# A change to a kernel

A Trainium2 kernel in Tile. Each change is traced through the code before it is run; then its result is given, and at the end why.

## The inputs

From the reference program:

~~~python
D_MODEL = 1024
BATCH = 1
SEQ = 512
DEPTH = 1
CHUNK = 64
HGRN_WIDTH = D_MODEL // 2
CONV_WIDTH = D_MODEL - HGRN_WIDTH
HGRN_EXPAND = 128
HGRN_HEADS = HGRN_WIDTH // HGRN_EXPAND
HGRN_HEAD_V = HGRN_WIDTH // HGRN_HEADS
CONV_KERNEL = 31
IN_COLS = 4 * HGRN_WIDTH + 2 * CONV_WIDTH
N_EXPERTS = 16
N_EXPERT_GROUPS = 4
EXPERTS_PER_GROUP = N_EXPERTS // N_EXPERT_GROUPS
TOP_K = 2
D_EXPERT = D_MODEL // 2
ALPHA = (2 * DEPTH) ** 0.25
BETA = (8 * DEPTH) ** -0.25
EPS = 1e-5
kernel_name = "hybrid_hgrn2_conformer_conv_grouped_moe_deepnorm"
_first_inputs = setup_inputs
_narrow_inputs = setup_inputs
~~~

The reference program's inputs, by name, type and shape:

~~~text
x: float32 [1, 512, 1024]
c: float32 [1, 1024]
ada_w: float32 [1, 1024, 6144]
ada_b: float32 [1, 6144]
w_in: float32 [1, 1024, 3072]
b_in: float32 [1, 3072]
hgrn_lb: float32 [1, 512]
hgrn_norm_w: float32 [1, 128]
conv_w: float32 [1, 31, 512]
conv_b: float32 [1, 512]
conv_ln_g: float32 [1, 512]
conv_ln_b: float32 [1, 512]
w_out: float32 [1, 1024, 1024]
b_out: float32 [1, 1024]
ln1_g: float32 [1, 1024]
ln1_b: float32 [1, 1024]
router_w: float32 [1024, 16]
router_bias: float32 [16]
w_gate: float32 [1, 16, 1024, 512]
w_up: float32 [1, 16, 1024, 512]
w_down: float32 [1, 16, 512, 1024]
ln2_g: float32 [1, 1024]
ln2_b: float32 [1, 1024]
~~~

## The kernel

This version passes the check below. Parts that the changes do not touch are left out, as marked.

~~~python
import math
from contextlib import ExitStack
from types import SimpleNamespace
import concourse.bass as bass
import concourse.tile as tile
from concourse import mybir
F32 = mybir.dt.float32
F32R = mybir.dt.float32r
F16 = mybir.dt.float16
BF16 = mybir.dt.bfloat16
I32 = mybir.dt.int32
AF = mybir.ActivationFunctionType
OP = mybir.AluOpType
AX = mybir.AxisListType
ET = mybir.EngineType
PSUM = bass.MemoryType.PSUM
T = 512
D = 1024
# ... lines 19 to 46 left out
class Static:
    def __init__(self, flat):
        at = [0]
        def take(n):
            at[0] += n
            return flat[:, at[0] - n:at[0]]
        def chh(t):
            return t.rearrange("p (c h r) -> p c h r", c=4, h=2)
        self.XS, self.XT, self.HB, self.SL = take(512), chh(take(512)), take(256), take(256)
        self.hT, self.o, self.XG = take(256), [take(512) for _ in range(3)], [take(512) for _ in range(2)]
        self.oh, self.iota, self.lo = take(512), take(512).bitcast(I32), take(1024)
        self.row, self.lw = take(1), take(1)
        self.m = [take(4) for _ in range(4)]
# ... lines 60 to 65 left out
class Router:
    def __init__(self, nc, K, work):
        self.nc, self.K, self.work = nc, K, work
# ... lines 69 to 71 left out
    def choose(self, bank):
        nc, K, work = self.nc, self.K, self.work
# ... lines 74 to 76 left out
        v.tensor_tensor(sb, K.sg, K.rbias[:, None, :].to_broadcast([128, 4, 16]), op=OP.add)
# ... lines 78 to 91 left out
        v.tensor_tensor(eq, gs, gm[:, :, None].to_broadcast([128, 4, 4]), op=OP.is_equal)
        v.tensor_tensor(eq, eq, K.gcode[:, None, :].to_broadcast([128, 4, 4]), op=OP.mult)
        v.tensor_reduce(gm, eq, axis=AX.X, op=OP.max)
        v.tensor_tensor(eq, eq, gm[:, :, None].to_broadcast([128, 4, 4]), op=OP.is_equal)
        sel = self.sel = work.tile([128, 4, 16], BF16)
        v.scalar_tensor_tensor(sel.rearrange("p t (g e) -> p (t g) e", e=4), rank.rearrange("p (a e) -> p a e", e=4), 2.0,
                               eq.rearrange("p t g -> p (t g)")[:, :, None].to_broadcast([128, 16, 4]),
# ... lines 99 to 101 left out
        nc.tensor.matmul(pos, K.tri, sel, start=True, stop=False, skip_group_check=True)
        for t in range(3):
            nc.tensor.matmul(pos[:, t + 1:, :], K.onesb, sel[:, t:t + 1, :].to_broadcast([128, 3 - t, 16]),
                             start=False, stop=t == 2, skip_group_check=True)
        for t in range(4):
            nc.tensor.matmul(pc[:, 64:80], K.onesb, sel[:, t, :], start=t == 0, stop=t == 3, skip_group_check=True)
        for t in range(4):
            nc.tensor.matmul(pc[:16, 80:81], sel[:, t, :], K.onesb[:, :1], start=t == 0, stop=t == 3, skip_group_check=True)
# ... lines 110 to 113 left out
    def first_rows(self, bank, bank2, rows):
        nc, K, work = self.nc, self.K, self.work
# ... lines 116 to 118 left out
        oh = work.tile([128, 4, 64])
        for t in range(4):
            v.tensor_scalar(oh[:, t, :], K.iota65[:, 1:65], m[:, t:t + 1], None, op0=OP.is_equal)
        p = bank()
        def product(ts):
            for t in ts:
                for hf in range(2):
                    pe.matmul(p[64 * hf:64 * hf + 64, :], oh[:, t, :], rows[t][:, hf * 512:hf * 512 + 512],
# ... lines 127 to 131 left out
        s.activation(xr, p, AF.Copy)
        pt = bank2()
        for c in range(4):
            pe.transpose(pt[:, c * 128:(c + 1) * 128], xr[:, c * 128:(c + 1) * 128], K.ident)
        self.hot()
        modulate(v, K, K.st.XT0, pt.rearrange("p (c h r) -> p c h r", c=4, h=2))
    def order(self, bank):
        nc, K, work = self.nc, self.K, self.work
# ... lines 140 to 144 left out
        v.tensor_scalar(key, cnt, K.keymc, K.keyac, op0=OP.mult, op1=OP.add)
        v.tensor_tensor(row, row, K.keya, op=OP.add)
# ... lines 147 to 149 left out
        oh = work.tile([16, 16])
        v.tensor_scalar(oh, K.seq, rank[:, 0:1], None, op0=OP.is_equal)
        v.tensor_tensor(row, oh, K.placei, op=OP.mult)
# ... lines 153 to 155 left out
        v.tensor_scalar(dg, K.ident[:16, :16], place, None, op0=OP.mult)
        ps = bank()
        nc.tensor.matmul(ps[0:16, 0:16], K.onesb[:16, :16], dg, start=True, stop=True, skip_group_check=True)
# ... lines 159 to 166 left out
        before = work.tile([16, 16], BF16)
        v.scalar_tensor_tensor(before, ps[0:16, 0:16], place, nb.to_broadcast([16, 16]), op0=OP.is_gt, op1=OP.mult)
        nc.tensor.matmul(ps[:, 64:80], K.onesb[:16, :], before, start=True, stop=True, skip_group_check=True)
        nbb = work.tile([16, 1], BF16)
        v.tensor_copy(nbb, nb)
        nc.tensor.matmul(ps[0:1, 48:49], nbb, K.onesb[:16, 0:1], start=True, stop=True, skip_group_check=True)
        nc.tensor.matmul(ps[0:16, 80:81], before, K.onesb[:16, 0:1], start=True, stop=True, skip_group_check=True)
        for i, c in enumerate((rows, K.eidc, cnt)):
            nc.tensor.matmul(ps[0:1, 96 + 16 * i:112 + 16 * i], c, oh, start=True, stop=True, skip_group_check=True)
# ... lines 176 to 181 left out
    def small(self, bank):
        nc, K, work = self.nc, self.K, self.work
# ... lines 184 to 190 left out
        nc.tensor.matmul(ps[0:1, 0:32], K.onesb[:16, 0:1], at, start=True, stop=True, skip_group_check=True)
        v.tensor_copy(K.cnt[:, 64:96], ps[0:1, 0:32])
    def places(self):
        nc, K, work = self.nc, self.K, self.work
        v = nc.vector
        base = self.base[:, None, :].to_broadcast([128, 4, 16])
# ... lines 197 to 204 left out
        v.tensor_tensor(s1, code, hi[:, :, None].to_broadcast([128, 4, 16]), op=OP.is_equal)
        v.tensor_tensor(sels[:, 0].rearrange("p (t e) -> p t e", t=4), self.sel, s1, op=OP.subtract)
        both = work.tile([128, 2, 64])
        v.tensor_tensor(both, sels, at[:, None, :].to_broadcast([128, 2, 64]), op=OP.mult)
        slot = work.tile([128, 8])
        v.tensor_reduce(slot, both.rearrange("p k (t e) -> p (k t) e", t=4), axis=AX.X, op=OP.add)
        si, li = (work.tile([128, 8], I32) for _ in range(2))
        lo, col = (work.tile([128, 8]) for _ in range(2))
        v.tensor_copy(si, slot)
        v.tensor_scalar(li, si, 63, None, op0=OP.bitwise_and)
        v.tensor_copy(lo, li)
        v.tensor_tensor(col, slot, lo, op=OP.subtract)
        v.tensor_scalar(col, col, 64.0, None, op0=OP.subtract)
        return lo, col
    def weights(self):
        K, work, v = self.K, self.work, self.nc.vector
        wv = work.tile([128, 2, 64])
        v.tensor_tensor(wv, self.sels, K.sg.rearrange("p t e -> p (t e)")[:, None, :].to_broadcast([128, 2, 64]), op=OP.mult)
# ... lines 223 to 228 left out
        v.tensor_tensor(r, ws, rec[:, None, :].to_broadcast([128, 2, 4]), op=OP.mult)
        r = r.rearrange("p k t -> p (k t)")
        cut = work.tile([128, 8], BF16)
        for i in range(3):
            v.tensor_copy(cut, r)
            v.tensor_tensor(K.st.parts[:, i], self.oh, cut[:, :, None].to_broadcast([128, 8, 64]), op=OP.mult)
            if i < 2:
                v.tensor_tensor(r, r, cut, op=OP.subtract)
    def hot(self):
        K, work, v = self.K, self.work, self.nc.vector
        lo, col = self.places()
        self.oh, self.toks = (work.tile([128, 8, 64], F16) for _ in range(2))
        v.tensor_tensor(self.oh, K.iota65[:, None, 0:64].to_broadcast([128, 8, 64]), lo[:, :, None].to_broadcast([128, 8, 64]),
                        op=OP.is_equal)
        v.tensor_tensor(self.toks, self.oh, K.tokc[:, :, None].to_broadcast([128, 8, 64]), op=OP.mult)
# ... lines 244 to 246 left out
        nc, K, work = self.nc, self.K, self.work
# ... lines 248 to 254 left out
        v.tensor_scalar(K.idx, pi, K.hm2, None, op0=OP.add)
        v.tensor_scalar(K.idx, K.idx, 1023, None, op0=OP.bitwise_and)
# ... lines 257 to 268 left out
    def weight_tables(self, bank, between):
        nc, K = self.nc, self.K
# ... lines 271 to 280 left out
        for q in range(2):
            nc.tensor.matmul(pb[64 * q:64 * q + 64, 64:96], K.ident[0:64, 0:64], w, start=True, stop=True, skip_group_check=True)
        for q in range(4):
            nc.tensor.matmul(pb[32 * q:32 * q + 32, 128:160], K.ident[0:32, 0:32], w[0:32], start=True, stop=True,
                             skip_group_check=True)
        between(2)
        nc.scalar.activation(K.w64, pb[:, 64:96], AF.Copy)
        nc.scalar.activation(K.w32, pb[:, 128:160], AF.Copy)
def modulate(v, K, xT, pt):
    shape = [128, 4, 2, 64]
    v.tensor_tensor(xT, pt, K.scT[:, :, :, None].to_broadcast(shape), op=OP.mult)
    v.tensor_tensor(xT, xT, K.shT[:, :, :, None].to_broadcast(shape), op=OP.add)
def ident_const(nc, K, C, W):
# ... lines 294 to 296 left out
    K.ident = C.tile([128, 128], F32, name="ident")
    v.tensor_scalar(K.ident, io, 0.0, None, op0=OP.is_equal)
    K.rexp = C.tile([128, 4], F32, name="rexp")
    v.memset(K.rexp, -0.5)
def moe_consts(nc, K, C, W):
# ... lines 302 to 304 left out
    K.tri = C.tile([128, 128], BF16, name="tri")
    v.tensor_scalar(K.tri, io, 0.0, None, op0=OP.is_gt)
    K.onesb = C.tile([128, 128], BF16, name="onesb")
    v.memset(K.onesb, 1.0)
    io2 = W.tile([128, 32], I32, name="io2")
    g.iota(io2, pattern=[[64, 32]], base=0, channel_multiplier=0)
    K.iotab = C.tile([128, 32], F16, name="iotab")
# ... lines 312 to 314 left out
    K.iota65 = C.tile([128, 65], F16, name="iota65")
# ... lines 316 to 318 left out
    K.tokc = C.tile([128, 8], F32, name="tokc")
# ... lines 320 to 322 left out
    K.qm4 = C.tile([128, 1], F32, name="qm4")
    K.hm2 = C.tile([128, 1], F32, name="hm2")
    K.pad32 = C.tile([128, 1], F32, name="pad32")
    K.pad64 = C.tile([128, 1], F32, name="pad64")
# ... lines 327 to 331 left out
    v.tensor_scalar(K.pad32, K.pad32, K.qm4, 2048.0, op0=OP.subtract, op1=OP.add)
    v.tensor_scalar(K.pad64, K.pad64, K.hm2, 1024.0, op0=OP.subtract, op1=OP.add)
    K.gcode = C.tile([128, 4], F32, name="gcode")
# ... lines 335 to 345 left out
    K.keym, K.keya = cs[:, 1, :], cs[:, 2, :]
    K.eidc, K.keymc, K.keyac = cs[:, 3, 0:1], cs[:, 4, 0:1], cs[:, 5, 0:1]
    K.placei = cs[:, 0, :]
    K.seq = C.tile([16, 16], F32, name="seq")
    for i, r in enumerate((*range(16 - NF, 16), *SEQ)):
        v.memset(K.seq[:, i:i + 1], float(r))
    K.sid = C.tile([128, 16], F32, name="sid")
    v.tensor_copy(K.sid, K.ident[:, 0:16])
    for j in range(1, 4):
        v.tensor_tensor(K.sid, K.sid, K.ident[:, 32 * j:32 * j + 16], op=OP.add)
    K.sg = C.tile([128, 4, 16], F32, name="sg")
    K.rbias = C.tile([128, 16], F32, name="rbias")
    K.scT = C.tile([128, 4, 2], F32, name="scT")
    K.shT = C.tile([128, 4, 2], F32, name="shT")
    K.cnt = C.tile([1, 160], I32, name="cnt_i")
def moe_tables(K, C):
    K.idx = C.tile([128, 32], I32, name="idx_i")
    K.dst32 = C.tile([128, 32], I32, name="dst32")
    K.dst64 = C.tile([128, 32], I32, name="dst64")
    K.g2q = C.tile([128, 256], F32, name="g2q")
    K.g2h = C.tile([128, 512], F32, name="g2h")
class Weights:
    def __init__(self, nc, K, wp, X4, w_gate, w_up, w_down):
        self.nc, self.K, self.w = nc, K, (w_gate, w_up, w_down)
        ring = [wp.tile([128, 1024], F32, name=f"wt{i}", bufs=1) for i in range(28)]
        ring = [K.R[:, k * 1024:k * 1024 + 1024] for k in range(8)] + [ring[i] for i in RING] + X4[1:]
        self.ring = ring
    def gu(self, x, k):
        return self.ring[12 * (x % 3) + k]
    def dn(self, x, f):
        return self.ring[12 * (x % 3) + 8 + f]
    def load_gu(self, x, k, wg, wu):
        w = self.gu(x, k).rearrange("p (u n) -> p u n", u=2)
        return [self.nc.sync.dma_start(w[:, u, :], src[k * 128:(k + 1) * 128, :]) for u, src in enumerate((wg, wu))]
    def load_dn(self, x, f, wd):
        return self.nc.sync.dma_start(self.dn(x, f), wd[f * 128:(f + 1) * 128, :])
    def static(self, x):
        wg, wu, wd = (w[x] for w in self.w)
        for k in range(8):
            if x:
                self.load_gu(x, k, wg, wu)
        for f in range(4):
            self.load_dn(x, f, wd)
    def of(self, at):
        return (w[bass.ds(at, 1), :, :].rearrange("o r n -> (o r) n") for w in self.w)
def moe(nc, tc, K, ctx, work, W, n2d, zd, out):
    v, g, s, pe = nc.vector, nc.gpsimd, nc.scalar, nc.tensor
    st = K.st
    z, y, skip = ([W.gu(x, t) for t in range(4)] for x in (16, 17, 15))
    whole, lower, upper = slice(0, D), slice(0, 512), slice(512, D)
    pairs = ctx.enter_context(tc.tile_pool(name="mq", bufs=1, space=PSUM, side="right"))
    pz = [pairs.tile([128, 2, 512], F32, name=f"pz{t}", bufs=1) for t in (2, 3)]
    first = ExitStack()
    psum = first.enter_context(tc.tile_pool(name="mp", bufs=1, space=PSUM, reuse_waits="tile"))
    pg = psum.tile([128, 2, 256], F32, name="pg", bufs=1)
    pt = psum.tile([128, 4, 2, 64], F32, name="pt", bufs=1)
    n2h = n2d.rearrange("t (h c) -> (t h) c", h=2)
    def gather(i, to):
        i = min(i, 31)
        return g.indirect_dma_start(out=to, out_offset=None, in_=n2h,
                                    in_offset=bass.IndirectOffsetOnAxis(ap=K.idx[:, i:i + 1], axis=0))
    def turned_rows():
        for c in range(4):
            i = pe.transpose(pt[:, c], st.XS[:, c * 128:(c + 1) * 128], K.ident)
        return i
    def up(eng, w, xT, n, k):
        m, nt, cw = 32 * n, 4 // n, 128 * n
        h, c = divmod(k, 4)
        w = w.rearrange("p (u n) -> p u n", u=2)
        for j in range(nt):
            i = eng.matmul(pg[m * j:m * j + m, :, 0:cw], xT[:, c, h, 0:m], w[:, :, cw * j:cw * j + cw],
                           start=k == 0, stop=k == 7)
        return i
    def down(eng, x, n):
        m, nt, dw = 32 * n, 4 // n, 256 * n
        for f in range(4):
            j, c = divmod(f, n)
            for q in range(nt):
                i = eng.matmul(po[m * q:m * q + m, 0:dw], st.hT[:, c * 128 + j * m:c * 128 + j * m + m],
                               W.dn(x, f)[:, dw * q:dw * q + dw], start=f == 0, stop=f == 3)
        return i
    todo = {0: (0, 1, 2, 3, 4, 5), 1: (6,), 2: (7,)}
    def between(i):
        for k in todo.get(i, ()):
            up(pe, W.gu(0, k), st.XT0, 2, k)
    bank = lambda: psum.tile([128, 512], F32, name="tbl", bufs=2)
    with tc.manual_schedule():
        for p in (pz[0][:, 0, :], pz[1][:, 0, :]):
            s.activation(p.rearrange("p (a n) -> p a n", a=4), K.onesb[:, None, :].to_broadcast([128, 4, 128]), AF.Copy)
        s.activation(st.SL[:, 0:1], K.rexp[:, 0:1], AF.Silu)
        K.router.tables(bank, between)
        gather(1, st.XS)
        K.router.weight_tables(bank, between)
        s.activation(st.SL, pg[:, 0, :], AF.Silu)
        v.tensor_tensor(st.HB, pg[:, 1, :], st.SL, op=OP.mult)
        K.router.small(bank)
        turned_rows()
        modulate(v, K, st.XT, pt)
    first.close()
    psum = ctx.enter_context(tc.tile_pool(name="mr", bufs=1, space=PSUM))
    pz = [psum.tile([128, 2, 512], F32, name=f"pz{t}", bufs=1) for t in range(2)] + pz
    pg = pz[2][:, 0, :].rearrange("p (u n) -> p u n", u=2)
    pt = pz[2][:, 1, :].rearrange("p (c h r) -> p c h r", c=4, h=2)
# ... lines 449 to 455 stand in the diff
    def wait(eng, s_, n):
        eng.wait_ge(s_, n)
        eng.sem_inc(s_, -n)
    def take(eng, name, n=1):
        wait(eng, sem[name], n)
    def blocks(eng, body):
        nb = eng.value_load(K.cnt[0:1, 48:49], min_val=64 * 16, max_val=64 * 31)
        for i in range(1, 31):
            if i < 16:
                body(i)
            else:
                with eng.If(nb > 64 * i):
                    body(i)
        return nb
    def is_small(eng, i):
        if isinstance(i, int) and i == 0:
            return None
        at = K.cnt[0:1, 64 + i:65 + i] if isinstance(i, int) else K.cnt[0:1, bass.ds(i + 64, 1)]
        return eng.value_load(at, min_val=0, max_val=1)
    def by_size(eng, r, large, little):
        if r is None:
            return large()
        with eng.If(r > 0):
            little()
        with eng.Else():
            large()
    with tc.tile_critical():
        with nc.Block() as block:
            @block.tensor
            def _(pe):
                pe.sem_inc(sem["e"], 1)
                pe.sem_inc(sem["x"], 1)
                rows = [pe.alloc_register(f"moe_rows{i}") for i in range(3)]
                def load(x, at):
                    pe.reg_load(rows[x % 3], K.cnt[0:1, at:at + 1] if isinstance(at, int) else K.cnt[0:1, bass.ds(at, 1)])
                def turn():
                    for c in range(2):
                        i = pe.transpose(ph[:, c * 128:(c + 1) * 128], st.HB[:, c * 128:(c + 1) * 128], K.ident)
                    i.then_inc(sem["t"], 1)
                def block_(x, n, fresh, nxt=None):
                    for k in range(8):
                        if k == 4:
                            turn()
                        if fresh and k % 2 == 0:
                            wait(pe, full_g[x % 3][k // 2], 64)
                        if k == 6 and nxt:
                            nxt()
                        i = up(pe, W.gu(x, k), st.XT, n, k)
                    i.then_inc(sem["u"], 1)
                    take(pe, "g")
                    turned_rows().then_inc(sem["pv"], 1)
                def product(x, n):
                    down(pe, x, n).then_inc(sem["d"], 1)
                def mark(name, n):
                    pe.matmul(ph[0:32, 300:301], K.onesb[:, 0:32], K.onesb[:, 0:1], start=True, stop=True,
                              skip_group_check=True).then_inc(sem[name], n)
                def rest(x):
                    with pe.If_lt(rows[x % 3], 65):
                        pass
                    with pe.Else():
                        with pe.Fori(64, rows[x % 3], 64):
                            take(pe, "e")
                            take(pe, "x")
                            block_(x, 2, False)
                            take(pe, "h")
                            product(x, 2)
                    mark("fg", 8)
                def by_rows(x, f):
                    with pe.If_lt(rows[x % 3], 33):
                        f(1)
                    with pe.Else():
                        f(2)
                def finish(x):
                    take(pe, "h")
                    by_rows(x, lambda n: product(x, n))
                def place(x, nxt):
                    take(pe, "e")
                    take(pe, "x")
                    by_rows(x, lambda n: block_(x, n, True, nxt))
                    finish(x - 1)
                    mark("fd", 4)
                    wait(pe, full_d[x % 3], 64)
                    rest(x)
                load(0, 0)
                load(1, 1)
                wait(pe, full_d[0], 64)
                rest(0)
                with pe.Fori(0, 15, 3) as at:
                    place(1, lambda: load(2, at + 2))
                    place(2, lambda: load(0, at + 3))
                    with pe.If_ne(rows[0], 0):
                        place(3, lambda: load(1, at + 4))
                take(pe, "e")
                turn()
                with pe.If_ne(rows[0], 0):
                    finish(15)
# ... lines 552 to 562 stand in the diff
                def rows_in(i):
                    s.wait_ge(sem[f"ga{i % 2}"], 16 * (i // 2))
                    s.activation(st.XS, st.XG[i % 2], AF.Copy).then_inc(sem["v2"], 1)
                    take(s, "v2")
                    s.sem_inc(sem["g"], 1)
                    s.sem_inc(sem["xf"], 1)
                def body(i):
                    take(s, "u")
                    s.activation(st.SL, pg[:, 0, :], AF.Silu).then_inc(sem["s"], 1)
                    take(s, "pg")
# ... lines 573 to 590 stand in the diff
            def _(v):
                def turned():
                    take(v, "t")
                    v.tensor_copy(st.hT, ph[:, 0:256]).then_inc(sem["h"], 1)
                def body(i):
                    turned()
                    take(v, "s")
                    v.tensor_tensor(st.HB, pg[:, 1, :], st.SL, op=OP.mult).then_inc(sem["e"], 1)
                    take(v, "pv")
                    v.sem_inc(sem["pg"], 1)
                    v.tensor_tensor(st.XT, pt, K.scT[:, :, :, None].to_broadcast([128, 4, 2, 64]), op=OP.mult).then_inc(sem["v"], 1)
                    take(v, "v")
                    v.tensor_tensor(st.XT, st.XT, K.shT[:, :, :, None].to_broadcast([128, 4, 2, 64]),
                                    op=OP.add).then_inc(sem["x"], 1)
                    j = i - 1
                    r = is_small(v, j)
                    take(v, "d")
                    if j >= 3:
                        v.wait_ge(sem[f"sc{j % 3}"], 16 * (j // 3))
                    def scaled(n, w, g2):
                        v.scalar_tensor_tensor(st.o[j % 3][:, :256 * n], po[:, :256 * n], w[:, j:j + 1], g2, op0=OP.mult,
                                               op1=OP.mult).then_inc(sem["o"], 1)
                    by_size(v, r, lambda: scaled(2, K.w64, K.g2h), lambda: scaled(1, K.w32, K.g2q))
                nb = blocks(v, body)
                take(v, "z")
                c = (nb >> 6) - 1
                turned()
                def ones(n, dst, q0, w):
                    col = dst[:, bass.ds(c, 1)]
                    v.tensor_scalar(st.row, col, q0, n / 4, op0=OP.subtract, op1=OP.mult)
                    v.tensor_copy(st.lw, w[:, bass.ds(c, 1)]).then_inc(sem["v"], 1)
                    take(v, "v")
                    v.tensor_scalar(st.oh, st.iota, st.row, None, op0=OP.is_equal)
                def results(n, g2):
                    m, dw = 32 * n, 256 * n
                    for q in range(4 // n):
# ... lines 627 to 633 stand in the diff
                    results(2, K.g2h)
                def little():
                    ones(1, K.dst32, K.qm4, K.w32)
                    take(v, "d")
                    results(1, K.g2q)
                by_size(v, is_small(v, c), large, little)
                def added(t):
                    m = st.m[t]
                    v.wait_ge(sem["fp"], t + 1)
                    v.wait_ge(sem[f"z{t}"], 16)
                    zt = z[t].rearrange("p (a n) -> p a n", a=2)
# ... lines 645 to 653 stand in the diff
                    v.wait_ge(sem["fr"], t + 1)
# ... lines 655 to 665 stand in the diff
                both(3, lower)
                both(3, upper)
            @block.gpsimd
            def _(g):
                def fetch(i):
                    gather(i, st.XG[i % 2]).then_inc(sem[f"ga{i % 2}"], 16)
                def added(j):
                    g.wait_ge(sem[f"sc{j % 3}"], 16 * (j // 3 + 1))
                fetch(2)
                fetch(3)
                g.memset(st.lo, 0.0)
                g.iota(st.iota, pattern=[[1, 512]], base=1, channel_multiplier=0)
                g.drain().then_inc(sem["z"], 1)
                def body(i):
                    take(g, "xf")
                    fetch(i + 3)
                    j = i - 1
                    r = is_small(g, j)
                    take(g, "o")
                    if j:
                        added(j - 1)
                    def move(dw, dst):
                        g.indirect_dma_start(out=zd.rearrange("r (q c) -> (r q) c", c=dw),
                                             out_offset=bass.IndirectOffsetOnAxis(ap=dst[:, j:j + 1], axis=0),
                                             in_=st.o[j % 3][:, :dw], in_offset=None,
                                             compute_op=OP.add).then_inc(sem[f"sc{j % 3}"], 16)
                    by_size(g, r, lambda: move(512, K.dst64), lambda: move(256, K.dst32))
                nb = blocks(g, body)
                for i in range(16, 32):
                    with g.If(nb == 64 * i):
                        added(i - 2)
                        g.sem_inc(sem["zl"], 1)
                def spread(t):
                    m = st.m[t]
                    g.wait_ge(sem["fq"], t + 1)
# ... lines 701 to 717 stand in the diff
                    for k in range(4 if i else 0):
                        sp.sem_inc(full_g[i][k], 64)
                    sp.sem_inc(full_d[i], 64)
                for x in range(3, NE):
                    n = sp.value_load(K.cnt[0:1, 32 + x:33 + x], min_val=0, max_val=512)
                    take(sp, "fg", 8)
                    with sp.If(n > 0):
                        wg, wu, wd = W.of(sp.value_load(K.cnt[0:1, 16 + x:17 + x], min_val=0, max_val=NE - 1))
                        for k in range(8):
                            for i in W.load_gu(x, k, wg, wu):
                                i.then_inc(full_g[x % 3][k // 2], 16)
                        take(sp, "fd", 4)
                        for f in range(4):
                            W.load_dn(x, f, wd).then_inc(full_d[x % 3], 16)
                    with sp.Else():
                        for k in range(4):
                            sp.sem_inc(full_g[x % 3][k], 64)
                        take(sp, "fd", 4)
                        sp.sem_inc(full_d[x % 3], 64)
                take(sp, "fg", 8)
                take(sp, "zl")
                for t in range(4):
                    sp.dma_start(z[t], zd[t * 128:(t + 1) * 128, :]).then_inc(sem[f"z{t}"], 16)
# ... lines 741 to 751 stand in the diff
    st = work.tile([128, n // 512, 6], F32, name=tag + "st", bufs=n_)
    for i in range(n // 512):
        v.bn_stats(st[:, i, :], z[:, i * 512:(i + 1) * 512])
    mv = work.tile([128, 3], F32, name=tag + "mv", bufs=n_)
    v.bn_aggr(mv[:, 0:2], st.rearrange("p a b -> p (a b)"))
    v.tensor_scalar(mv[:, 1:2], mv[:, 1:2], EPS, None, op0=OP.add)
    nc.gpsimd.tensor_tensor(mv[:, 2:3], mv[:, 1:2], K.rexp[:, 0:1], op=OP.pow)
    return mv[:, 0:1], mv[:, 2:3]
NCH = 8
Q4 = 11
T2 = 8
SH = (0, -1, -1)
PR = 2
WARM = 12
AHEAD = {(4, 3): 5}
W4 = 3
WB = 3
NACT = 8
LIM = 80.0
def load_smalls(nc, K, W, I):
    rows = W.tile([128, 128], F32, name="rows")
    nc.vector.memset(rows, 0.0)
    r = 0
    K.c0 = {}
    for nm, n in (("b_in", 24), ("conv_b", 4), ("conv_ln_g", 4), ("conv_ln_b", 4), ("hgrn_norm_w", 1)):
        nc.scalar.dma_start(rows[r:r + n, :], I[nm].rearrange("o (r c) -> (o r) c", c=128))
        K.c0[nm] = r
        r += n
    nc.scalar.dma_start(rows[r:r + 16, :], I["ada_b"][:, 0:2048].rearrange("o (r c) -> (o r) c", c=128))
    K.c0["ada_b"] = r
    cw = W.tile([31, 512], F32, name="cw")
    nc.scalar.dma_start(cw, I["conv_w"][0])
    return rows, cw
def turn_rows(nc, K, C, psum, rows):
    v = nc.vector
    pt = psum.tile([128, 512], F32, name="ms", bufs=2)
    nc.tensor.transpose(pt[:, :128], rows, K.ident)
    K.cols = C.tile([128, 64], F32, name="cols")
    v.tensor_copy(K.cols, pt[:, :64])
    K.nbf = C.tile([128, 4], F32, name="nbf")
    v.tensor_scalar(K.nbf, K.cols[:, 4:8], -1.0, None, op0=OP.mult)
    r = K.c0["ada_b"]
    v.tensor_scalar(K.cols[:, r + 8:r + 16], K.cols[:, r + 8:r + 16], 1.0, None, op0=OP.add)
def turn_conv(nc, K, C, psum, cw):
    v = nc.vector
    pw = psum.tile([128, 512], F32, name="ms", bufs=2)
    for m in range(4):
        nc.tensor.transpose(pw[:, m * 31:(m + 1) * 31], cw[:, m * 128:(m + 1) * 128], K.ident[:31, :31])
    K.convw = C.tile([128, 4, 31], F32, name="convw")
    v.tensor_copy(K.convw.rearrange("p m j -> p (m j)"), pw[:, :124])
class Views:
    def __init__(self, alloc):
        self.alloc = alloc
    def tile(self, shape, dt, name):
        n = math.prod(shape[1:])
        t = self.alloc()[:shape[0], :n]
        if dt != F32:
            t = t.bitcast(dt)
        if len(shape) == 3:
            t = t.rearrange("p (a b) -> p a b", a=shape[1])
        return t
def col(K, nm, i):
    c = K.c0[nm] + i
    return K.cols[:, c:c + 1]
class Load:
    def __init__(self, eng, base, per):
        self.eng, self.base, self.per, self.at = eng, base, per, 0.0
    def __getattr__(self, name):
        f = getattr(self.eng, name)
        def call(out, *a, **k):
            n = math.prod(out.shape[1:])
            wide = name == "transpose" or name == "matmul" and a[1].dtype == F32
            self.at += 1.0 if "dma" in name else self.base + self.per * n * (3 if wide else 1)
            return f(out, *a, **k)
        return call
def mixer(nc, tc, K, I, psum, P, modd, spill, n2d, zd):
    v, g, s = Load(nc.vector, 0.15, 0.001), Load(nc.gpsimd, 0.1, 0.0022), Load(nc.scalar, 0.2, 0.0008)
    pe = Load(nc.tensor, 0.0, 0.00042)
    banks, summing = [0], [False]
    def ms():
# ... lines 832 to 841 left out
    Q = [P[2].tile([128, 1024], F32, name=f"q{i}") for i in range(Q4)]
# ... lines 843 to 878 left out
    def ada_first(c):
        parts0[c] = aq[4 * c:4 * c + 4]
        for i, w in enumerate(parts0[c]):
            c0 = (i // 2) * 1024 + c * 256
            src = I["ada_w"][(i % 2) * 512:(i % 2) * 512 + 512, c0:c0 + 256]
            nc.sync.dma_start(w.rearrange("p (k n) -> p k n", k=4), src.rearrange("(k p) n -> p k n", p=128))
# ... lines 885 to 887 left out
    pe.transpose(pc[:, :8], crow, K.ident[:8, :8])
# ... lines 889 to 892 left out
    K.one4 = P[0].tile([128, 1], F32, name="one4")
    v.tensor_reduce(K.one4, K.ident[:, 0:128:32], axis=AX.X, op=OP.add)
    st = [layer_stats(nc, K, P[0], xns[0], 1024, "x")]
    v.tensor_tensor(cond, cond, pc[:, :8], op=OP.mult)
    v.tensor_copy(condr, cond[:, :, None].to_broadcast([128, 8, 32]))
# ... lines 898 to 921 left out
    def turned_x(k):
        p = pj()
        for t in range(4):
            pe.transpose(p[:, t * 128:(t + 1) * 128], xns[t][:, k * 128:(k + 1) * 128], K.ident)
        s.activation(X[:, k, :], p, AF.Copy)
    def modulated(k):
        sh, sc = mcol[:, k, 0:1], mcol[:, k, 1:2]
        s.activation(U[:, k, :], X[:, k, :], AF.Identity, bias=sh, scale=sc)
# ... lines 930 to 939 left out
    def split(i, eng=None):
        if i < len(srcs) and i not in parts:
            fetch(i)
            if i >= 30:
                H, L = ((aw() if i == 30 else w4()).bitcast(F32R).rearrange("p (k n) -> p k n", k=2) for _ in range(2))
# ... lines 945 to 947 left out
            if i >= 28:
                v.tensor_tensor(raws[i], raws[i], bc["g1"][:, None, 512:1024].to_broadcast([128, 2, 512]), op=OP.mult)
            s.activation(H, raws[i], AF.Copy)
            (eng or g).tensor_tensor(L, raws[i], H.bitcast(F32), op=OP.subtract)
            parts[i] = H, L
    def step(i, out, channel_major, within=None):
# ... lines 954 to 961 left out
        for m in range(4):
            sl = slice(m * 128, (m + 1) * 128)
            for kk in range(2):
# ... lines 965 to 968 left out
                if channel_major:
                    prods = ((H[:, kk, sl], U[:, k, :]), (H[:, kk, sl], U[:, 8 + k, :]), (L[:, kk, sl], U[:, k, :]))
                else:
                    prods = ((U[:, k, sl], H[:, kk, :]), (U[:, k, sl], L[:, kk, :]), (U[:, 8 + k, sl], H[:, kk, :]))
# ... lines 973 to 987 left out
    def project(gi, channel_major, between=None, within=None, last=None):
        out = [pj() for _ in range(4)]
        for st in range(4):
# ... lines 991 to 1002 left out
    p4 = [pj() for _ in range(4)]
    def turn(t):
        for k in range(4):
            pe.transpose(p4[k][:, t * 128:(t + 1) * 128], xns[t][:, k * 128:(k + 1) * 128], K.ident)
# ... lines 1007 to 1009 left out
    for k in range(4):
        s.activation(X[:, k, :], p4[k], AF.Copy)
# ... lines 1012 to 1039 left out
    for m, p in enumerate(pca):
        t_ = P[1].tile([128, 512], F32, name="cv", bufs=4)
        s.activation(t_, p, AF.Identity, bias=col(K, "b_in", 16 + m))
        ca.append(t_)
    for m, p in enumerate(project(1, True)):
        sgm = t2()
        s.activation(sgm, p, AF.Sigmoid, bias=col(K, "b_in", 20 + m))
# ... lines 1047 to 1053 left out
    acc = [P[1].tile([128, 512], F32, name="cv", bufs=4) for _ in range(4)]
    part, summed, sums = {}, [0], {}
    nd = 31 - NACT
    def conv_act(m, j):
        def f():
# ... lines 1059 to 1062 left out
            s.activation(pr, ap_[:, m, j:j + 512], AF.Copy, scale=K.convw[:, m, j:j + 1])
# ... lines 1064 to 1092 left out
    fa = []
    early = P[0].tile([128, 1], F32, name="early")
    g.memset(early, 0.0)
    for h in range(4):
        s.activation(kk_[h], pf[h], AF.Sigmoid, bias=K.nbf[:, h:h + 1], scale=-1.0)
        a_ = t2()
        s.activation(a_, pf[h], AF.Abs, bias=col(K, "b_in", 4 + h))
        f_ = bb()
        v.tensor_scalar(f_, pf[h], col(K, "b_in", 4 + h), 0.0, op0=OP.add, op1=OP.min)
        fa.append((a_, f_))
    def logs(h):
        if h == 0:
            for a_, f_ in fa:
                s.activation(a_, a_, AF.Exp, scale=-1.0)
            for a_, f_ in fa:
                s.activation(a_, a_, AF.Ln, bias=1.0)
            s.activation(early, early, AF.Silu)
        for a_, f_ in fa[2 * h - 2:2 * h] if h < 3 else ():
# ... lines 1111 to 1113 left out
    def take_q(pq):
        for h in range(4):
            s.activation(q_[h], pq[h], AF.Silu, bias=col(K, "b_in", h))
# ... lines 1117 to 1120 left out
    def decays(h):
        if h < 4:
# ... lines 1123 to 1127 left out
            df, e2f, e3, ef = (t2() for _ in range(4))
            d = df.rearrange("p (c i) -> p c i", c=NCH)
            v.tensor_tensor(d, b, b[:, :, 31:32].to_broadcast([128, NCH, 64]), op=OP.subtract)
            v.tensor_tensor(e2f.rearrange("p (c i) -> p c i", c=NCH), b[:, :, 63:64].to_broadcast([128, NCH, 64]), b,
# ... lines 1132 to 1137 left out
            s.activation(df, df, AF.Exp, scale=-1.0)
# ... lines 1139 to 1175 left out
    def more_ada(n):
        for _ in range(n):
# ... lines 1178 to 1196 left out
    def check():
        v.tensor_reduce(exm, ext.rearrange("p a b c -> p (a b c)"), axis=AX.X, op=OP.max)
        px = ms()
        pe.transpose(px[0:1, 0:128], exm, K.ident)
        v.tensor_reduce(exr, px[0:1, 0:128], axis=AX.X, op=OP.max)
        v.tensor_scalar(bad, exr, LIM, None, op0=OP.is_gt)
    def scores(h):
# ... lines 1204 to 1206 left out
        for t in range(4):
            sl = slice(t * 128, (t + 1) * 128)
            pe.matmul(p5[:, t, :, 1, :], kk_[h][:, sl], q5[:, t, :, 1, :], start=True, stop=True)
# ... lines 1210 to 1212 left out
        for c in range(2):
            v.copy_predicated(m5[:, :, c, 1, :], c5[:, :, c, 1, :], p5[:, :, c, 1, :])
            rows = slice(64 * c, 64 * c + 32)
# ... lines 1216 to 1218 left out
    def turned(h):
        pk = ms()
        for t in range(4):
            sl = slice(t * 128, (t + 1) * 128)
            pe.transpose(pk[:, sl], X[:, 4 + h, sl], K.ident)
        kTs[h] = t2()
        s.activation(kTs[h], pk, AF.Copy)
    def states(h):
        S = K.R[:, 4216 + 896 * h:5112 + 896 * h].rearrange("p (c n) -> p c n", c=7)
# ... lines 1228 to 1239 left out
    def rows_of(nm, i, src):
        bc[nm] = Q[i]
        g.dma_start(bc[nm], bcast_rows(src, 1024))
# ... lines 1243 to 1262 left out
    def put_h(i, p, gain=None):
        if gain is None:
            s.activation(U[:, i, :], p, AF.Copy)
            v.tensor_tensor(U[:, 8 + i, :], p, U[:, i, :].bitcast(F32), op=OP.subtract)
        else:
            s.activation(U[:, i, :], p, AF.Copy, scale=gain)
            v.scalar_tensor_tensor(U[:, 8 + i, :], p, gain, U[:, i, :].bitcast(F32), op0=OP.mult, op1=OP.subtract)
    def outputs(h):
        S = SS[h]
        p = ms()
        for t in range(4):
            sl = slice(t * 128, (t + 1) * 128)
            pe.matmul(p[:, sl], SC[h][:, sl], vt[t][:, h * 128:(h + 1) * 128], start=True, stop=False,
                      skip_group_check=True)
            for i in range(2):
                c = 2 * t + i
                if c:
                    pe.matmul(p[64 * i:64 * i + 64, sl], X[:, h, c * 64:(c + 1) * 64], S[:, c - 1, :],
                              start=False, stop=i == 1, skip_group_check=True)
        sq = t2()
        s.activation(sq, p, AF.Square)
# ... lines 1284 to 1295 left out
    def turn(h, ha):
        pt = ms()
        for t in range(4):
            pe.transpose(pt[:, t * 128:(t + 1) * 128], ha[:, t, :], K.ident)
# ... lines 1300 to 1320 left out
    for t in range(4):
        p = pj()
        for m in range(4):
            pe.transpose(p[:, m * 128:(m + 1) * 128], acc[m][:, t * 128:(t + 1) * 128], K.ident)
# ... lines 1325 to 1335 left out
    def conv_out(m):
        p = ms()
        for t in range(4):
            pe.transpose(p[:, t * 128:(t + 1) * 128], cn[t][:, m * 128:(m + 1) * 128], K.ident)
        ga, be = col(K, "conv_ln_g", m), col(K, "conv_ln_b", m)
        l_ = t2()
        s.activation(U[:, 4 + m, :], p, AF.Silu, bias=be, scale=ga)
        s.activation(l_, p, AF.Silu, bias=be, scale=ga)
# ... lines 1344 to 1353 left out
    out = [pj() for _ in range(4)]
# ... lines 1355 to 1378 left out
    for nm in ("l1g", "l1b"):
        s.activation(bc[nm], bc[nm], AF.Copy, scale=ALPHA)
# ... lines 1381 to 1383 left out
    def residual(t, n, p, eng):
        ns = slice(n * 512, (n + 1) * 512)
# ... lines 1386 to 1409 left out
    def product(t):
        p = pj()
        sl = slice(t * 128, (t + 1) * 128)
        for i in range(8):
            k = i ^ 4
            H, L = parts[28 + i // 2]
            for j, (x, y) in enumerate(((U[:, k, sl], H[:, k % 2, :]), (U[:, k, sl], L[:, k % 2, :]),
                                        (U[:, 8 + k, sl], H[:, k % 2, :]))):
# ... lines 1418 to 1429 left out
    def scaled(t):
        z = xz[:, t, :]
        s.activation(z, z, AF.Copy, scale=sts[t][1])
# ... lines 1433 to 1443 left out
    def sum2_act(t):
        z, skip = xz[:, t, :], Q[2 + t]
        mv = P[0].tile([128, 5], F32, name="zmv", bufs=8)
        s.activation(skip, z, AF.Copy, scale=-1.0 / D, accum_out=mv[:, 0:1])
        s.activation(skip, z, AF.Square, bias=mv[:, 0:1], accum_out=mv[:, 1:2])
        g.tensor_scalar(mv[:, 1:2], mv[:, 1:2], 1.0 / D, ALPHA * ALPHA * EPS, op0=OP.mult, op1=OP.add)
# ... lines 1450 to 1453 left out
    def norm2(t, act=True):
        z = xz[:, t, :]
        n2 = Q[2 + t]
        if act:
            s.activation(n2, z, AF.Identity, bias=sts[t][0], scale=sts[t][1])
# ... lines 1459 to 1463 left out
    def rows_to(dst, t, src):
        g.dma_start(dst[t * 128:(t + 1) * 128, :], src)
    def residual_out(t):
        rows_to(zd, t, xz[:, t, :])
    def turned2(t):
        n2 = zt[t]
        uT = uTs[t] = K.st.late[t % 2].rearrange("p (k j) -> p k j", k=8)
        for hf in range(2):
            p = ms()
            for k in range(4):
                kk = hf * 4 + k
                pe.transpose(p[:, k * 128:(k + 1) * 128], n2[:, kk * 128:(kk + 1) * 128], K.ident)
            if t >= 2 and hf:
                v.tensor_copy(uT[:, 4:8, :], p.rearrange("p (k j) -> p k j", k=4))
            else:
                s.activation(uT[:, hf * 4:hf * 4 + 4, :], p.rearrange("p (k j) -> p k j", k=4), AF.Copy)
    def logits(t):
# ... lines 1481 to 1486 left out
        s.activation(part, p[:, :128], AF.Identity, bias=lgb)
# ... lines 1488 to 1497 left out
    scaled(0)
# ... lines 1499 to 1501 left out
    for i in range(2):
        for c in range(4):
            pe.transpose(pm[:, c * 128:(c + 1) * 128], rows2[i][:, c * 128:(c + 1) * 128], K.ident)
# ... lines 1505 to 1509 left out
    for hf in range(2):
        for i, dst in ((1, K.scT), (0, K.shT)):
            v.tensor_copy(dst[:, :, hf], mod2[:, i, :, 2 * (1 - i) + hf])
    sum1(1)
    norm1a(1)
    scaled(1)
# ... lines 1516 to 1519 left out
    for hf in range(2):
        for c in range(4):
            k = hf * 4 + c
            pe.matmul(pm[:16, :1], rw[:, k, :], mod2[:, 0, c, 2 + hf:3 + hf], start=k == 0, stop=k == 7)
# ... lines 1524 to 1529 left out
    scaled(2)
# ... lines 1531 to 1560 left out
    for _ in range(WARM):
        pe.matmul(idle, K.onesb, K.onesb[:, None, :].to_broadcast([128, 4, 128]), start=True, stop=True)
# ... lines 1563 to 1566 left out
def general(nc, tc, K, ms, bad, spill, SC, t2):
    v, g, s, pe = nc.vector, nc.gpsimd, nc.scalar, nc.tensor
    flag = nc.values_load(bad[0:1, 0:1], engines=(ET.PE, ET.Activation, ET.DVE, ET.Pool), min_val=0, max_val=1)
    with tc.If(flag > 0, label="general"):
        for h in range(4):
            v.memset(SC[h], 0.0)
        for h in range(4):
# ... lines 1574 to 1579 left out
            for lv in range(7):
                x_ = t2()
                if lv:
# ... lines 1583 to 1585 left out
                    mid = bv[:, :, 0, n - 1:n].to_broadcast([128, nb, n])
# ... lines 1587 to 1595 left out
                for t in range(4):
                    sl = slice(t * 128, (t + 1) * 128)
                    pe.matmul(p[:, sl], left[:, sl], right[:, sl], start=True, stop=True)
                v.copy_predicated(SC[h].rearrange("p (t j) -> p t j", t=4), K.lmask[:, lv, None, :].to_broadcast([128, 4, 128]),
                                  p.rearrange("p (t j) -> p t j", t=4))
def mix_consts(nc, K, C, W):
    v, g = nc.vector, nc.gpsimd
    K.smask = C.tile([128, 512], BF16, name="smask")
    v.memset(K.smask, 1.0)
    v.memset(K.smask.rearrange("p (c i) -> p c i", i=64)[:, :, 0:1], 0.0)
    st = W.tile([128, 3, 128], I32, name="st")
# ... lines 1607 to 1611 left out
    K.lmask = K.R[:, 7800:8024].bitcast(mybir.dt.uint8).rearrange("p (a n) -> p a n", a=7)
    K.cmask = W.tile([128, 128], F32, name="cmask")
# ... lines 1614 to 1620 left out
    K.cmask4 = K.R[:, 8024:8152].bitcast(mybir.dt.uint8)
    v.tensor_copy(K.cmask4.rearrange("p (t j) -> p t j", t=4), K.cmask[:, None, :].to_broadcast([128, 4, 128]))
def hybrid(tc, ctx, I, out):
    nc = tc.nc
    K = SimpleNamespace()
    modd = nc.dram_tensor("modd", (4, 512), F32, kind="Internal").ap()
    spill = nc.dram_tensor("spill", (3, 4, 128, 512), F32, kind="Internal").ap()
    n2d = nc.dram_tensor("n2d", (T, D), F32, kind="Internal").ap()
    zd = nc.dram_tensor("zd", (T + 64, D), F32, kind="Internal").ap()
    C = ctx.enter_context(tc.tile_pool(name="C", bufs=1))
    K.C = C
    K.X = C.tile([128, 8, 512], F32, name="X")
    K.R = C.tile([128, 8192], F32, name="R")
    inner = ExitStack()
    K.U = inner.enter_context(tc.tile_pool(name="UP", bufs=1, side="right")).tile([128, 16, 512], F32R, name="U")
# ... lines 1636 to 1638 left out
        K.st = Static(pool.tile([128, 8192], F32, name="flat"))
        K.router = Router(nc, K, Scratch(K.st.scratch))
    K.statics = statics
# ... lines 1642 to 1646 left out
    K.w32, K.w64 = X4[0][:, 0:32], X4[0][:, 32:64]
    K.st.ln2g, K.st.ln2b = X4[1], X4[2]
    with tc.tile_pool(name="tb", bufs=1, reuse_waits="tile") as tb, tc.tile_pool(name="wp", bufs=1, side="right", reuse_waits="tile") as wp:
        moe_tables(K, tb)
        nc.gpsimd.dma_start(K.g2q, bass.AP(tensor=modd.tensor, offset=modd.offset + 2 * 512, ap=[[256, 4], [0, 32], [1, 256]]))
        nc.gpsimd.dma_start(K.g2h, bass.AP(tensor=modd.tensor, offset=modd.offset + 2 * 512, ap=[[512, 2], [0, 64], [1, 512]]))
        W = Weights(nc, K, wp, X4, I["w_gate"][0], I["w_up"][0], I["w_down"][0])
        with tc.manual_schedule():
            for x in range(3):
                W.static(x)
            nc.sync.dma_start(K.st.ln2g, bcast_rows(I["ln2_g"], D))
            nc.sync.dma_start(K.st.ln2b, bcast_rows(I["ln2_b"], D))
        with ExitStack() as st, tc.tile_pool(name="mw", bufs=1, reuse_waits="tile") as mw:
# ... lines 1660 to 1662 left out
def kernel(**inputs):
# ... lines 1664 to 1667 left out
    arrays, I = {}, {}
    for name in _INS:
        a = _np.ascontiguousarray(inputs[name])
        arrays[f"in_{name}_dram"] = a
        I[name] = nc.dram_tensor(f"in_{name}_dram", a.shape, mybir.dt.from_np(a.dtype), kind="ExternalInput").ap()
    for name in ("x", "ada_w", "w_in", "w_out"):
        I[name] = I[name][0]
    out = nc.dram_tensor("out_0_dram", (1, T, D), F32, kind="ExternalOutput").ap()
# ... lines 1676 to 1680 left out
~~~

## The check

Each version is built for the chip and then run in the instruction-level simulator with its race detector on. The run must end, and the outputs must be finite and agree with the reference within bounds. A version can fail by a data race, a semaphore race, a deadlock, NaN or inf, wrong values, a read of memory that it has not written, or a refusal by the build. The simulator fills memory that was never written with NaN and refuses most reads of bytes that still belong to an earlier tile. Tile gives a tile its slot at its first write; tiles of one tag take their slots in the order in which the code first writes them, while other ready work may be reordered; a deadlock over slots is found when the kernel is built. The race detector takes semaphore waits and drains, with what follows from them, as order. Queue order serves between TensorE's matmuls and transposes, except in the row-tile case below; on another engine it does not order a compute instruction's write after an earlier compute instruction's read, whatever the distance. It also counts as data races, when nothing orders them, two engines on one PSUM bank and 32-partition quadrant, reads included; two matmuls from different row tiles of one tiling mode into one bank and quadrant; and two Pool instructions in which different Q7 cores both read or both write the same 16 partitions, the cores being counted from each operand's start partition. A wait on an engine's compute instruction covers its earlier compute instructions. Most reads of SBUF or PSUM bytes last written under another tensor's name are refused, padding included.

## Change 1, to the kernel above

~~~diff
--- before.py
+++ after.py
@@ -449,7 +449,7 @@
     ph, po = pz[3][:, 0, :], pz[3][:, 1, :]
     names = ["u", "s", "e", "v", "t", "h", "pv", "pg", "x", "g", "xf", "d", "o", "z", "fg", "fd", "zl", "ln", "v2"]
     names += [f"ga{i}" for i in range(2)] + [f"sc{i}" for i in range(3)]
-    names += ["ob", "fp", "fa", "fm", "fq", "fw", "fr", "fc", "fk", "fo", "fb", "st"] + [f"z{t}" for t in range(4)]
+    names += ["ob", "fp", "fa", "fm0", "fm1", "fm2", "fm3", "fq", "fw", "fr", "fc", "fb", "st"] + [f"z{t}" for t in range(4)]
     sem = {n: tc.alloc_semaphore("moe_" + n) for n in names}
     full_g = [[tc.alloc_semaphore(f"moe_g{i}{k}") for k in range(4)] for i in range(3)]
     full_d = [tc.alloc_semaphore(f"moe_d{i}") for i in range(3)]
@@ -552,11 +552,21 @@
                 with pe.Else():
                     finish(14)
                 take(pe, "x")
-                take(pe, "ob")
-                for t in range(4):
+                for _ in range(8):
+                    pe.matmul(pz[0][:, 0, :], K.onesb, K.onesb[:, None, :].to_broadcast([128, 4, 128]), start=True, stop=True)
+                for t, hf in ((0, 0), (1, 0), (0, 1), (1, 1)):
+                    if t == 0:
+                        take(pe, "ob")
+                    i = pe.matmul(pz[t][:, hf, :], st.oh[:, 128 * t:128 * t + 128], st.lo[:, 512 * hf:512 * hf + 512],
+                                  start=True, stop=True)
+                    if hf:
+                        i.then_inc(sem["fp"], 1)
+                for t in (2, 3):
+                    pe.wait_ge(sem[f"z{t}"], 16)
                     for hf in range(2):
-                        i = pe.matmul(pz[t][:, hf, :], st.oh[:, 128 * t:128 * t + 128], st.lo[:, 512 * hf:512 * hf + 512],
-                                      start=True, stop=True)
+                        p, sl = pz[t][:, hf, :], slice(512 * hf, 512 * hf + 512)
+                        pe.matmul(p, st.oh[:, 128 * t:128 * t + 128], st.lo[:, sl], start=True, stop=False)
+                        i = pe.matmul(p, K.ident, z[t][:, sl], start=False, stop=True)
                     i.then_inc(sem["fp"], 1)
             @block.scalar
             def _(s):
@@ -573,18 +583,18 @@
                     rows_in(i + 2)
                 rows_in(2)
                 blocks(s, body)
+                def total(t):
+                    s.wait_ge(sem["fp"], t + 1)
+                    s.activation(skip[t].rearrange("p (a n) -> p a n", a=2), pz[t], AF.Copy, scale=-1.0 / D,
+                                 accum_out=st.m[t][:, 1:2]).then_inc(sem[f"fm{t}"], 1)
                 def spread(t):
-                    s.wait_ge(sem["fm"], t + 1)
-                    s.activation(skip[t], z[t], AF.Square, bias=st.m[t][:, 1:2],
-                                 accum_out=st.m[t][:, 2:3]).then_inc(sem["fq"], 1)
-                def scaled(t):
-                    s.wait_ge(sem["fc"], t + 1)
-                    s.wait_ge(sem["fr"], t + 1)
-                    s.activation(y[t], y[t], AF.Copy, scale=st.m[t][:, 3:4]).then_inc(sem["fk"], 1)
+                    s.wait_ge(sem[f"fm{t}"], 1)
+                    src, dst = (z[t], skip[t]) if t < 2 else (pz[t], skip[t].rearrange("p (a n) -> p a n", a=2))
+                    s.activation(dst, src, AF.Square, bias=st.m[t][:, 1:2], accum_out=st.m[t][:, 2:3]).then_inc(sem["fq"], 1)
                 spread(0)
-                scaled(0)
+                total(2)
                 spread(1)
-                scaled(1)
+                total(3)
                 spread(2)
                 spread(3)
             @block.vector
@@ -627,7 +637,8 @@
                         sl = slice(m * q, m * q + m)
                         i = v.scalar_tensor_tensor(st.lo[sl, dw * q:dw * q + dw], po[sl, :dw], st.lw[sl], g2[sl],
                                                    op0=OP.mult, op1=OP.mult)
-                    i.then_inc(sem["ob"], 1)
+                        if dw * q + dw in (512, 1024):
+                            i.then_inc(sem["ob"], 1)
                 def large():
                     ones(2, K.dst64, K.hm2, K.w64)
                     take(v, "d")
@@ -645,21 +656,24 @@
                     v.scalar_tensor_tensor(zt, pz[t], 1.0, zt, op0=OP.mult, op1=OP.add,
                                            accum_out=m[:, 0:1]).then_inc(sem["fa"], 1)
                     take(v, "fa")
-                    v.tensor_scalar(m[:, 1:2], m[:, 0:1], -1.0 / D, None, op0=OP.mult).then_inc(sem["fm"], 1)
+                    v.tensor_scalar(m[:, 1:2], m[:, 0:1], -1.0 / D, None, op0=OP.mult).then_inc(sem[f"fm{t}"], 1)
                 def centred(t):
-                    v.wait_ge(sem["fm"], t + 1)
-                    v.scalar_tensor_tensor(y[t], z[t], st.m[t][:, 1:2], st.ln2g, op0=OP.add, op1=OP.mult).then_inc(sem["fc"], 1)
+                    v.wait_ge(sem[f"fm{t}"], 1)
+                    h = "p (a n) -> p a n"
+                    src, dst, g_ = ((z[t], y[t], st.ln2g) if t < 2 else
+                                    (pz[t], y[t].rearrange(h, a=2), st.ln2g.rearrange(h, a=2)))
+                    v.scalar_tensor_tensor(dst, src, st.m[t][:, 1:2], g_, op0=OP.add, op1=OP.mult).then_inc(sem["fc"], 1)
                 def both(t, c):
                     v.wait_ge(sem["fc"], t + 1)
                     v.wait_ge(sem["fr"], t + 1)
                     v.scalar_tensor_tensor(y[t][:, c], y[t][:, c], st.m[t][:, 3:4], st.ln2b[:, c], op0=OP.mult,
                                            op1=OP.add).then_inc(sem["fb"], 1)
                 added(0)
+                added(1)
                 centred(0)
-                added(1)
                 centred(1)
-                added(2)
-                added(3)
+                both(0, whole)
+                both(1, whole)
                 centred(2)
                 both(2, whole)
                 centred(3)
@@ -701,17 +715,8 @@
                     g.tensor_scalar(m[:, 2:3], m[:, 2:3], 1.0 / D, EPS, op0=OP.mult, op1=OP.add).then_inc(sem["fw"], 1)
                     take(g, "fw")
                     g.tensor_tensor(m[:, 3:4], m[:, 2:3], K.rexp[:, 0:1], op=OP.pow).then_inc(sem["fr"], 1)
-                def moved(t, c):
-                    g.wait_ge(sem["fk"], t + 1)
-                    g.tensor_tensor(y[t][:, c], y[t][:, c], st.ln2b[:, c], op=OP.add).then_inc(sem["fo"], 1)
-                spread(0)
-                moved(0, lower)
-                spread(1)
-                moved(0, upper)
-                spread(2)
-                moved(1, lower)
-                spread(3)
-                moved(1, upper)
+                for t in range(4):
+                    spread(t)
             @block.sync
             def _(sp):
                 for i in range(3):
@@ -741,11 +746,10 @@
                 def store(t, name, n, c=whole):
                     sp.wait_ge(sem[name], n)
                     sp.dma_start(out[t * 128:(t + 1) * 128, c], y[t][:, c]).then_inc(sem["st"], 16)
-                store(0, "fo", 2)
-                store(2, "fb", 1)
-                store(1, "fo", 4)
-                store(3, "fb", 2, lower)
-                store(3, "fb", 3, upper)
+                for t in range(3):
+                    store(t, "fb", t + 1)
+                store(3, "fb", 4, lower)
+                store(3, "fb", 5, upper)
                 sp.wait_ge(sem["st"], 80)
 def layer_stats(nc, K, work, z, n, tag, n_=2):
     v = nc.vector
~~~

### Trace

1. The hunks in order.
- H1: `fm` becomes `fm0..fm3`; `fk`, `fo` go.
- H2 (PE): eight new matmuls into `pz[0][:, 0, :]`; `ob` taken twice; tiles 0, 1 in order (0,0), (1,0), (0,1), (1,1); tiles 2, 3 wait `z{t}` and add `z[t]` through `K.ident`; `fp`.
- H3 (ACT): new `total(t)` reads `pz[2]`, `pz[3]`, writes `skip[t]`, `m[t][:, 1:2]`; `spread(2)`, `spread(3)` read `pz[t]`; `scaled` goes.
- H4 (DVE): `ob` raised per half of `st.lo`.
- H5 (DVE): `centred(2)`, `centred(3)` read `pz[t]`; `added(2)`, `added(3)` go; `both(0)`, `both(1)` arrive.
- H6 (Pool): `moved` goes.
- H7 (SP): stores wait `fb` 1 to 5.

2. The eight new matmuls. `pz[0]` is a tile of pool `mr` with two banks, while `pg`, `pt` lie in `pz[2]` and `ph`, `po` in `pz[3]`. The output is 4·128 = 512 fp32 columns, one bank, with bf16 operands, which is legal. Does another engine touch that bank in the window? The printed lines of the critical section show the first foreign access in `added(0)`, behind `v.wait_ge(sem["fp"], t + 1)`. The real matmul (0,0) follows in TensorE queue order with `start=True` and overwrites the dummy data. The earlier PE work used 32- and 64-column outputs with 128 contraction rows, so these are not different row tiles of one bank.

3. `ob` counts. For n=2: dw=512, q=0,1 give 512 and 1024, two increments. For n=1: dw=256, q=0..3 give 256, 512, 768, 1024, also two increments. PE takes `ob` at (0,0) and at (0,1), and the semaphore ends at 0.
Is the lower half ready at the first take? The increment sits on the instruction that finishes columns up to 512, and a wait on it covers earlier DVE instructions, including the write of `st.oh` in `ones`. The second take needs the second increment, which covers columns 512 to 1024. Both increments come from DVE in order. A counting semaphore taken against one producer is met by one increment each time.

4. Does PE overwrite `po` before `results` reads it? `po = pz[3][:, 1, :]` is written for t=3 only after the second `take(pe, "ob")`, which covers the last read of `po`. For `pz[2]`, `take(pe, "x")` covers DVE's last reads of `pt` and `pg[:, 1]`. ACT's last Silu read of `pg[:, 0]` raises `s`, DVE takes `s` and later raises `x`, so that read is ordered too. `ph` is read in `turned()`, which precedes `results` on DVE and is covered by `ob`.

5. `fp` counts. (0,1) raises it to 1, after (0,0); (1,1) raises it to 2; tile 2 to 3; tile 3 to 4. `added(0)` waits for 1 and reads both banks of `pz[0]` while PE writes only `pz[1]` and later tiles. `added(1)` waits for 2. `total(2)` waits for 3 and `total(3)` for 4. All increments come from PE.

6. The new `z[t]` reads on PE. `pe.wait_ge(sem[f"z{t}"], 16)` waits for the full count of one DMA on its own semaphore. The first matmul of each group has `st.oh` and `st.lo` in fp32, the second `K.ident` and `z[t]` in fp32, and each output fills one bank. The group is `start=True, stop=False` then `start=False, stop=True`, one group per bank, so it sums to `oh.T @ lo + z[t]`, the value that `added` formed before.

7. Mean for tiles 2, 3. `total` computes Copy with `scale=-1.0 / D` and accumulates 1024 elements into `m[:, 1:2]`, which is minus the mean. `spread(2)` waits `fm2` before it uses that value as bias, which closes the same-engine read. The same wait orders the second write of `skip[2]` after the first. Each `fm{t}` has one producer: DVE for 0 and 1, ACT for 2 and 3.

8. ACT queue: `spread(0)`, `total(2)`, `spread(1)`, `total(3)`, `spread(2)`, `spread(3)`. DVE queue: `added(0)`, `added(1)`, `centred(0)`, `centred(1)`, `both(0)`, `both(1)`, `centred(2)`, `both(2)`, `centred(3)`, `both(3)` twice.
Is there a cycle? `both(0)` needs `fr`≥1, from Pool `spread(0)`, from `fq`≥1, from `fm0`, which `added(0)` has raised. `both(1)` needs `fq`≥2, and ACT `spread(1)` sits behind `total(2)`, which needs only PE and the `z2` DMA. `centred(2)` needs `fm2`. Every wait can be met.

9. PSUM readers of `pz[2]`. ACT `spread(2)` reads both banks on all 128 partitions:
`src, dst = ... (pz[t], skip[t].rearrange(...))`.
DVE `centred(2)` reads the same banks:
`(pz[t], y[t].rearrange(h, a=2), st.ln2g.rearrange(h, a=2))`.
Are the two ordered? The Trainium skill, page "PSUM — Partial Sum Buffer", states that a ScalarE read together with a VectorE read on one bank and quadrant raises the collision error, and the check counts such a pair as a data race.
DVE's last waits before `centred(2)` are `fm2` (covers `total(2)`), `fr`≥2 from `both(1)` (covers `fq`=2, that is ACT `spread(1)`), and `fc`≥2. `spread(2)` raises `fq` to 3, and DVE learns of it only through `fr`≥3 in `both(2)`, which comes after `centred(2)`.
In the other direction, ACT's waits before `spread(2)` are `fp`≥4 and `fm2`. The waits on `fc` and `fr` left with `scaled`, and nothing that `centred(2)` raises reaches ACT. The two reads of `pz[2]` are unordered: a bank conflict. In the earlier version both instructions read `z[t]` in SBUF, where two reads do not conflict.

10. Readers of `pz[3]`. `centred(3)` follows `both(2)`, which covers `fq`=3 (`spread(2)`) and `fm3` (`total(3)`). ACT `spread(3)` raises `fq` to 4, which DVE awaits only in `both(3)`. ACT has no wait on DVE here either, so `spread(3)` and `centred(3)` form a second unordered pair.

11. Is the timing close? ACT starts `spread(2)` once `total(3)` is done, while DVE starts `centred(2)` after `both(0)` and `both(1)`, which follow `fr`≥1 and `fr`≥2. The two windows lie near each other, and the missing order holds on every schedule, whatever the overlap.

12. Remaining places. `both(t)` waits `fc`≥t+1 before it rewrites `y[t]` and `fr`≥t+1 before it reads `m[:, 3:4]`. `fb` rises to 1, 2, 3 for tiles 0 to 2, to 4 for the lower and 5 for the upper half of tile 3, which matches the stores. Five stores give 5·16 = 80 on `st`. The removed `moved` and `scaled` are replaced by `both(0)`, `both(1)`, with the same arithmetic `y·rstd + ln2b`. Semaphores: four names added, three removed, one more in total. The DVE op in `centred(2)` takes one PSUM tensor input, which is legal. `total` uses Copy with scale and `accum_out`, which the ScalarE instruction accepts with a PSUM source.

13. Weighing. Counts, values and liveness hold, and no printed line points to a refusal by the build. The first fault is the pair `spread(2)` on ScalarE and `centred(2)` on VectorE on the banks of `pz[2]`, which lacks any ordering wait on every schedule. The pair on `pz[3]` follows. The forecast is a data race reported as a PSUM bank conflict.

Verdict before the run: it fails with a data race (chance of passing: 5 in 100).

### Result

The version failed with a data race.

~~~text
PsumBankConflict: PSUM bank conflict (core 0): Activation READ(pz2_3142) and the earlier DVE READ(pz2_3142) both use PSUM bank 4, partitions 0-31, and nothing orders them: the earlier instruction is DVE instruction #682 and engine Activation is only synchronized with DVE instructions through #677.
Prior Instruction I-5448 : DVE TensorScalarPtr wait:S[moe_fm2]>=1 out=[dt.float32@wt24_3083_set:[[1024, 128], [1, 1024]]] in=[dt.float32@pz2_3142_set:[[1024, 128], [1, 1024]], dt.float32@flat_2800_set+6411:[[8192, 128], [1, 1]], dt.float32@X_58_set+1024:[[4096, 128], [1, 1024]]] op0=AluOpType.add reverse0=False op1=AluOpType.mult reverse1=False apply_transpose=False is_tensor_scalar_addr=False is_scalar_tensor_tensor=True is_tensor_tensor_scan=False negate_second_output=False  update:S[moe_fc]++1
Current Instruction I-4400 : ACT Activation wait:S[moe_fm2]>=1 out=[dt.float32@R_59_set+2048:[[8192, 128], [1, 1024]], dt.float32@flat_2800_set+6412:[[8192, 128], [1, 1]]] in=[dt.float32@pz2_3142_set:[[1024, 128], [1, 1024]], dt.float32@flat_2800_set+6411:[[8192, 128], [1, 1]], 1, 0] func=ActivationFunctionType.Square  update:S[moe_fq]++1
~~~

## Trying a fix

Step 9 found this pair: I-5448, DVE #682 raising moe_fc, is `centred(2)`; I-4400, raising moe_fq, is `spread(2)`; Activation knows DVE only through #677. ACT must wait for `fc` at 3, and at 4 for step 10's pair, since `both(2)` already awaits `spread(2)`.

~~~diff
--- before.py
+++ after.py
@@ -590,4 +590,6 @@
                 def spread(t):
                     s.wait_ge(sem[f"fm{t}"], 1)
+                    if t >= 2:
+                        s.wait_ge(sem["fc"], t + 1)
                     src, dst = (z[t], skip[t]) if t < 2 else (pz[t], skip[t].rearrange("p (a n) -> p a n", a=2))
                     s.activation(dst, src, AF.Square, bias=st.m[t][:, 1:2], accum_out=st.m[t][:, 2:3]).then_inc(sem["fq"], 1)
~~~

`fc` reaches 3 with `centred(2)` and 4 with `centred(3)`, so both ScalarE reads follow the VectorE reads. No cycle arises: `centred(2)` needs `fm2`, and `centred(3)` needs `fm3` and `both(2)`, which needs only `spread(2)`. The uncounted fourth `fc` comes after the wait for 3 through `fq` and `fr`. The counts are unchanged. A second fault hidden in the new tail is the remaining risk, and it looks small. Chance of passing: 88 in 100.

The patched version passed the check.

The pass confirms that the rest of the change runs, values included; the patched version was not run on a chip. It cures the fault and gives up the overlap of the two readers on tiles 2 and 3. "ACT must wait" is too strong: `centred(2)` could instead wait for `fr` at 3, and `centred(3)` for `fr` at 4. `both(2)` "needs only `spread(2)`" is false: it also waits for `fc` at 3, from `centred(2)`. No other place needs mending.

## Why change 1 failed

The deciding rule stands in the check and in the Trainium skill, page "PSUM — Partial Sum Buffer": two engines on one bank and quadrant collide, reads included. On a chip overlapping reads would raise status 1004 and mostly return wrong data.

Before the change each reader had its wait on `fm` and no order towards the other; both read `z[t]` in SBUF, which kept them safe.

The trace in hindsight. Step 9 decided it, with the missing wait in each direction.

Its list of ACT's waits is incomplete, and step 10's "ACT has no wait on DVE here either" is too broad: `spread(0)` and `spread(1)` wait on `fm0` and `fm1`, which DVE raises. Counted back from #682, the message's #677 is the instruction of `added(1)` that raises `fm1`. Both increments come before `centred(2)` in DVE's queue, so the conclusion stands.

Step 2 is too narrow where it says that the earlier PE work used 32- and 64-column outputs: the transposes in `turn()` and `turned_rows()` have 128. They too contract over 128 rows, so in the critical section no different row tiles meet in one bank.

The runs settle that the build accepts the PSUM-source `accum_out` Copy and the fp32 `K.ident` matmul, that the values agree with the reference, and that `pz[2]` is met first. The pair on `pz[3]` of step 10 was never reported by itself; the patched version orders it by the same wait, with `fc` at 4. Step 3 rests on printed lines: `ones`, `results` and their callers `large` and `little` all stand in the listing or the hunk.

To carry over. When a change moves the source of two consumers on ScalarE and VectorE from SBUF to PSUM, check, wherever they touch one bank and quadrant, that something orders the two consumers towards each other, directly or through another engine: a shared wait on the producer alone lets both onto it at once.
